# A change to a kernel

A Trainium2 kernel in raw Bass for eight cores. Each change is traced through the code before it is run; then its result is given, and at the end why.

## The inputs

From the reference program:

~~~python
D_MODEL = 1024
BATCH = 1
SEQ = 512
DEPTH = 1
PLE_DIM = 256
D_CONV = 512
CONV_A_WIDTH = 3
N_HEADS = 4
HEAD_K = 128
HEAD_V = 128
D_DN_K = N_HEADS * HEAD_K
D_DN_V = N_HEADS * HEAD_V
CONV_DN_WIDTH = 3
CHUNK = 64
D_FF = 4 * D_MODEL
EPS = 1e-6
SPLITS = (D_CONV, D_CONV, D_CONV, 2 * D_DN_K + D_DN_V, D_DN_V,
          N_HEADS, N_HEADS, N_HEADS, N_HEADS, D_MODEL, D_MODEL)
D_IN_PROJ = sum(SPLITS)
kernel_name = "hybrid_gated_conv_deltanet_encoder_block"
_drawn_inputs = setup_inputs
def setup_inputs(seed: int = 0) -> dict:
    key = jax.random.key(seed)
    ks = jax.random.split(key, 24)
    L = DEPTH
    f32 = jnp.float32
    def dense(k, fan_in, fan_out):
        return jax.random.normal(k, (L, fan_in, fan_out), f32) * fan_in ** -0.5
    def gain(k, n):
        return 1.0 + 0.02 * jax.random.normal(k, (L, n), f32)
    a_log_f = jnp.log(jax.random.uniform(ks[5], (L, N_HEADS), f32, 1.0, 16.0))
    a_log_b = jnp.log(jax.random.uniform(ks[6], (L, N_HEADS), f32, 1.0, 16.0))
    def dt_bias(k):
        u = jax.random.uniform(k, (L, N_HEADS), f32)
        dt = jnp.exp(u * (jnp.log(0.1) - jnp.log(0.001)) + jnp.log(0.001))
        return dt + jnp.log(-jnp.expm1(-dt))
    return {
        "x": jax.random.normal(ks[0], (BATCH, SEQ, D_MODEL), f32),
        "p": jax.random.normal(ks[1], (DEPTH, BATCH, SEQ, PLE_DIM), f32),
        "g_mix": gain(ks[2], D_MODEL),
        "w_in": dense(ks[3], D_MODEL, D_IN_PROJ),
        "conv_a": jax.random.normal(ks[4], (L, CONV_A_WIDTH, D_CONV), f32) * CONV_A_WIDTH ** -0.5,
        "conv_qkv": jax.random.normal(ks[7], (L, CONV_DN_WIDTH, 2 * D_DN_K + D_DN_V), f32) * CONV_DN_WIDTH ** -0.5,
        "a_log_f": a_log_f,
        "a_log_b": a_log_b,
        "dt_bias_f": dt_bias(ks[8]),
        "dt_bias_b": dt_bias(ks[9]),
        "g_dn_norm": gain(ks[10], HEAD_V),
        "w_a_out": dense(ks[11], D_CONV, D_MODEL),
        "w_dn_out": dense(ks[12], D_DN_V, D_MODEL),
        "w_o": dense(ks[13], D_MODEL, D_MODEL),
        "g_ffn": gain(ks[14], D_MODEL),
        "w_ff1": dense(ks[15], D_MODEL, D_FF),
        "w_ff2": dense(ks[16], D_FF, D_MODEL),
        "g_ple": gain(ks[17], D_MODEL),
        "w_ple_gate": dense(ks[18], D_MODEL, D_MODEL),
        "w_ple_proj": dense(ks[19], PLE_DIM, D_MODEL),
        "g_final": 1.0 + 0.02 * jax.random.normal(ks[20], (D_MODEL,), f32),
    }
def setup_inputs(seed=0):
    import zlib
    import numpy as np
    out = dict(_drawn_inputs(seed))
    spreads = {}
    factors = {'g_mix': 2.929,
     'a_log_f': 24.317,
     'g_dn_norm': 35.199,
     'g_ffn': 13.674,
     'g_ple': 200.0,
     'g_final': 25.949,
     'dt_bias_f': 51.32,
     'w_ple_gate': 24.48,
     'p': 8.0,
     'w_ple_proj': 8.0}
    for name, (base, spread) in spreads.items():
        noise = np.random.default_rng([zlib.crc32(name.encode()), seed]).standard_normal(out[name].shape)
        drawn = base * np.exp(spread * noise) if base else spread * noise
        out[name] = __import__('jax').numpy.asarray(drawn.astype(out[name].dtype))
    for name, factor in factors.items():
        out[name] = (out[name] * factor).astype(out[name].dtype)
    return out
~~~

## The kernel

This version passes the check below. Parts that the changes do not touch are left out, as marked.

~~~python
from contextlib import ExitStack
import numpy as np
import concourse.bass as bass
from concourse import mybir
ALU = mybir.AluOpType
ACT = mybir.ActivationFunctionType
F32 = mybir.dt.float32
F32R = mybir.dt.float32r
P = 128
N_CORES = 8
SEQ = 512
D = 1024
KD = D // P
H = 4
C = 64
CW = C + 2
CH = SEQ // C
XC = CH * CW
# ... lines 19 to 24 left out
DIRS = 2
D_FF = 4 * D
EPS = 1e-6
OWN = slice(C, P)
# ... lines 29 to 34 left out
SLAB = 2048
PW = 512
KS = SLAB // PW
KV_SLABS = 4
KV_TILES = 2 * KV_SLABS
# ... lines 40 to 63 left out
C_GMIX, C_GFFN, C_GPLE, C_GFIN = 0, 8, 16, 24
# ... lines 65 to 76 left out
M_ID = 0
# ... lines 78 to 135 left out
def make_schedule():
# ... lines 137 to 164 left out
    last = [("kv", H + 3, k) for k in range(KD)]
# ... lines 166 to 168 left out
    is_unit = lambda st: st[0] in ("kv", "unit", "halo")
# ... lines 170 to 181 left out
    upto(("kv", H, KD - 1))
    s += [("key_factors",), ("key_roots",), ("make_k", 0), ("make_k", 1)]
    upto(("kv_norm", H))
    s += [("split", H + 2), ("seed",), ("level", 1), ("first_inverse",), *(("kv", H + 1, k) for k in range(KD)),
          ("kv_norm", H + 1), *(("kv", H + 2, k) for k in range(KD)), ("split", H + 3)]
# ... lines 187 to 200 left out
    upto(("tokens", KV_TILES - 1))
# ... lines 202 to 221 left out
    s += rest
    s += [*job_units(pg)[:5], ("row_norm", 1), *job_units(pg)[5:], ("evac", pg)]
    return s + [("final",)]
# ... lines 225 to 230 stand in the diff
for _n, _step in enumerate(SCHEDULE):
    if _step[0] in ("unit", "halo"):
        _mms = (unit_matmuls if _step[0] == "unit" else halo_matmuls)(*_step[1:])
        for _i, _at in enumerate(_mms):
            LAST_USE[AT_SLAB[_at][0]] = _n, _i, _step, len(_mms)
            if AT_SLAB[_at][0] not in LOADS:
                LOADS.append(AT_SLAB[_at][0])
ENDS_AT = {}
for _s, (_n, _i, _step, _len) in sorted(LAST_USE.items(), key=lambda item: item[1][:2]):
    _j = _step[1]
    if _i == _len - 1 and not any(st[0] == _step[0] and st[1] == _j for st in SCHEDULE[_n + 1:]):
        SLAB_END[_s] = "job", _j
    else:
        SLAB_END[_s] = "used", _ended
# ... lines 245 to 251 stand in the diff
for _s in LOADS:
    _at = min(FREE_FROM)
    FREE_FROM.remove(_at)
    _, SLOT[_s], FREED_BY[_s] = _at
    USE[_s] = sum(SLOT[_o] == SLOT[_s] for _o in SLOT) - 1
    _last = LAST_USE[_s][0] if _s >= KV_SLABS else \
        SCHEDULE.index(("split", 2 * _s + 1) if _s else ("first_split", 1, 1))
    FREE_FROM.append((_last, SLOT[_s], _s))
def encoder_block(nc, x_in, x_own, p_own, stream, cols_in, masks_in, out):
    with ExitStack() as ctx:
        def sb(name, shape, dt=F32, stack=ctx):
            return stack.enter_context(nc.sbuf_tensor(name, shape, dt))
        def sem(name):
            return ctx.enter_context(nc.semaphore(name))
        ring_a = sb("ring_a", [P, SLOTS_A, SLAB])
# ... lines 267 to 269 left out
        ones = sb("ones", [P, P])
        n_own = sb("n_own", [P, KD, CW])
        p_t = sb("p_t", [P, 2, C])
        h_t = sb("h_t", [P, KD, C])
        h_tok = sb("h_tok", [P, PW])
# ... lines 275 to 281 left out
        beta = sb("beta", [P, NB, DIRS * H])
# ... lines 283 to 298 left out
        ring_c = sb("ring_c", [P, 2, SLAB])
        yx = sb("yx", [P, 2, GROUPS, GB, H, C])
        y, ax = yx[:, 0], yx[:, 1]
        a_wide = sb("a_wide", [P, SLAB])
        z_wide = sb("z_wide", [P, SLAB])
        own_decay = sb("own_decay", [P, H, C])
        first = ExitStack()
        xn = sb("xn", [P, KD, XC], F32, first)
        n_hi = sb("n_hi", [P, KD, XC], F32R, first)
        n_lo = sb("n_lo", [P, KD, XC], F32R, first)
        kv_hi = sb("kv_hi", [P, 2, SLAB // 2], F32R, first)
        kv_lo = sb("kv_lo", [P, 2, SLAB // 2], F32R, first)
        sq_x = sb("sq_x", [P, 1 + SQ_BUFS, XC], F32, first)
        rs = sb("rs", [P, 2, XC], F32, first)
        first.close()
        ring_b = sb("ring_b", [P, SLOTS_B, SLAB])
# ... lines 315 to 320 left out
        mixed = sb("mixed", [P, KD, C])
        sig = sb("sig", [P, 2, H, C])
        sig_d = sb("sig_d", [P, KD, C])
        ple = sb("ple", [P, KD, C])
# ... lines 325 to 327 left out
        q_sb = mixed[:].rearrange("p k n -> p (k n)")[:, 0:H * CW].rearrange("p (i n) -> p i n", n=CW)
        c_sb = ple[:, 0:H]
        halo_t = sig_d[:].rearrange("p k n -> p (k n)")[:, 0:KD * HALO_M].rearrange("p (k n) -> p k n", n=HALO_M)
# ... lines 331 to 358 left out
        o_acc, w_end, state = (by_head(k_lin, i) for i in (0, 1, 3))
        states = (state, w_end)
        o_junk = w_end
        merged, hg, out_sb = (k_lin[:, i * PW:(i + 1) * PW].rearrange("p (k n) -> p k n", n=C) for i in range(3))
# ... lines 363 to 369 stand in the diff
        extra = ctx.enter_context(nc.psum_tensor("extra", [P, 4, PW], F32))
        ident = masks[:, M_ID:M_ID + P]
        incl, strict, halves = (
            [masks[:, at + d * P:at + (d + 1) * P] for d in range(2)] for at in (M_INCL, M_STRICT, M_HALF))
        fold = masks[:, M_FOLD:M_FOLD + C]
        inc64 = [masks[:, M_INC64 + d * C:M_INC64 + (d + 1) * C] for d in range(DIRS)]
        off = [masks[:, M_OFF + l * C:M_OFF + (l + 1) * C] for l in range(LEVELS)]
        dirs = masks[:, M_DIR:M_DIR + NB * C].rearrange("p (b n) -> p b n", b=NB)
        in_half = [off[GROW][:, (1 - h) * Q:(1 - h) * Q + 1] for h in range(2)]
        x_in_s = [sem(f"x_landed{i}") for i in range(4)]
# ... lines 380 to 385 stand in the diff
        nown_s, nhi_s, nlo_s, w16_s, spread_s, kvn_s, head_s = (sem(n) for n in (
            "own_norm_made", "input_hi_made", "input_lo_made", "small_weights_scaled", "rstd_copied", "kv_normed",
            "head0_landed"))
# ... lines 389 to 396 stand in the diff
        kk_s, gap_s, gev_s, join_s, x_s, xt_s, tri_s = (by_group(n) for n in (
            "kk_done", "gap_done", "gap_copied", "x_joined", "x_made", "x_turned", "xt_widened"))
        ident32_s, seed_s, n_s, krun_s = (sem(n) for n in (
            "ident32_made", "seed_made", "level_made", "decayed_keys_made"))
        gx_s = by_group("gates_spread")
        scol_s, trix_s, ownx_s = sem("scan_columns_made"), sem("scan_inverse"), sem("own_inverse")
        maps_s, wmap_s, umap_s, link_s, smap_s = (sem(n) for n in (
            "maps_done", "w_map_made", "u_map_made", "links_done", "step_map_made"))
        step_s, sta_s, std_s, kept_s = (sem(n) for n in (
            "step_done", "state_made_by_scalar", "state_made_by_vector", "state_kept"))
        qkp_s, qkd_s, oqk_s = sem("own_qk_done"), sem("own_qk_decayed"), sem("own_qk_masked")
        rows_s, orow_s, oqp_s, oq_s, oin_s, oc_s, odiag_s = (sem(n) for n in (
            "own_rows_done", "own_rows_made", "own_q_done", "own_q_made", "own_o_done", "own_o_copied",
            "own_rstd_diagonal"))
        osq_s, omean_s, oroot_s, orstd_s, oturn_s, yd_s = (sem(n) for n in (
            "o_squared", "o_mean", "o_root", "o_rstd", "o_turned", "y_dn_made"))
        used_s, job_s, evac_s, turned_s = (sem(n) for n in (
            "slab_used", "job_done", "job_copied", "job_turned"))
        halo_s, qin_s, bxin_s, bx_s, ya_s, hres_s = (sem(n) for n in (
            "halo_made", "q_in", "bx_in", "bx_made", "ya_made", "residual_added"))
        fin_s = [sem(f"turned_read{i}") for i in range(2)]
        qtap_s, qs_s, qsq_s, gated_s, dmul_s, hadd_s, hg_s, hsq_s = (sem(n) for n in (
            "q_convolved", "q_silu", "q_squared", "a_gated", "merged", "ple_added", "residual_scaled",
            "residual_squared"))
        relu_s = sem("relu_made")
        htok_s, xturn_s, xtok_s, psig_s, fdiag_s, fturn_s = (sem(n) for n in (
            "token_residual_added", "x_own_turned", "x_own_copied", "ple_gate_made",
            "final_diagonal", "final_turned"))
        rsum_s, rvar_s, rroot_s, rrstd_s = (sem(n) for n in ("row_summed", "row_variance", "row_root", "row_rstd"))
        fsum_s, fvar_s, froot_s, done_s = (sem(n) for n in ("final_summed", "final_variance", "final_root",
                                                            "out_made"))
        dv_s, pl_s = sem("vector_steps"), sem("pool_steps")
        gate_x = (y, ax)
        def slab(s):
            r = SLOT[s]
            if r < SLOTS_A:
                return ring_a[:, r]
            if r < SLOTS_A + SLOTS_B:
                return ring_b[:, r - SLOTS_A]
            return late_slots[r - SLOTS_A - SLOTS_B]
        def wait_slab(eng, s):
            eng.wait_ge(slab_s[SLOT[s]], 16 * (USE[s] + 1))
        def residual_job(j):
            return JOBS[j][0][0] in ("wo", "f2")
        def wait_read(eng, j):
            if residual_job(j):
                eng.wait_ge(hres_s, 2 * sum(residual_job(i) for i in range(j + 1)))
            else:
                n = TURNS.index(j)
# ... lines 446 to 448 left out
        def tokens_of(j):
            return tok_sb[:, TURNS.index(j) % 2, :]
        def columns(t, c):
            return t[:, c * (PW // 2):(c + 1) * (PW // 2)]
        def kv_weights(i):
            return slab(i // 2).rearrange("p (k n) -> p k n", k=KD)[:, :, (i % 2) * P:(i % 2 + 1) * P]
# ... lines 455 to 459 left out
        def by_depth(t, i):
            return t[:, i % 2, :].rearrange("p (k n) -> p k n", k=KD)
        def depths(h):
            return slice(h * H, (h + 1) * H)
        def kv_psum(i):
            return dense[:, 2 * (i % 2):2 * (i % 2) + 2, 0:XC // 2]
# ... lines 466 to 478 left out
        def spread_over(m):
            return m.unsqueeze(1).unsqueeze(1).broadcast_to([P, GB, H, C])
# ... lines 481 to 484 left out
        def quarter(t):
            return slice(t * Q, (t + 1) * Q)
        def level_masked(eng, l):
            return eng.tensor_tensor(n_wide[l % 2], a_sets, off[l].unsqueeze(1).broadcast_to([P, SH, C]), ALU.mult)
        def small_cols(at, n):
            return cols[:, at:at + n]
        def over(col, n):
            return col.unsqueeze(len(col.shape)).broadcast_to([*col.shape, n])
        def over_group(m, p=slice(0, P), n=GH):
            return m[p].unsqueeze(1).broadcast_to([p.stop - p.start, n, C])
# ... lines 495 to 498 left out
        def half(e):
            return slice(e * C, (e + 1) * C)
        def heads_of(t):
            return t.rearrange("p (h n) -> p h n", h=H)
        def turned(j):
            return dense[:, 2 + TURNS.index(j) % 2, :]
        def turned_pair(j):
            return turned(j).rearrange("p (i e n) -> p i e n", i=H, e=2)
        def by_block(t):
            return t.rearrange("p (e i) n -> p i e n", e=2)
        def tiles(a, i):
            return a[:, i * H:(i + 1) * H, :]
        block = ctx.enter_context(nc.Block())
        @block.sync
# ... lines 513 to 519 stand in the diff
                elif by == "maps":
                    sp.wait_ge(maps_s, NB + 1)
                elif by == "scan":
                    sp.wait_ge(step_s, 5)
                elif by is not None and by < KV_SLABS:
                    for i in (2 * by, 2 * by + 1):
                        wait_split(sp, i)
# ... lines 527 to 533 stand in the diff
            for i in range(4):
                sp.dma_start(xn[:, 2 * i:2 * i + 2, :], x_in[:, 2 * i:2 * i + 2, :]).then_inc(x_in_s[i], 16)
                if i == 0:
                    sp.dma_start(first, from_first).then_inc(head_s, 16)
                elif i == 1:
                    sp.dma_start(second, from_second).then_inc(slab_s[SLOT[0]], 16)
            sp.dma_start(masks[:, 0:P], masks_in[:, 0:P]).then_inc(ident_s, 16)
            load(1)
            sp.dma_start(masks[:, P:], masks_in[:, P:N_KEPT]).then_inc(masks_in_s, 16)
            sp.dma_start(h_t[:], x_own).then_inc(own_in_s, 16)
            sp.dma_start(p_t[:], p_own).then_inc(p_in_s, 16)
            for s in LOADS[2:SLOTS_A]:
                load(s)
            for s in LOADS[SLOTS_A:]:
                load(s)
            for i in range(2):
                sp.wait_ge(done_s, i + 1)
                sp.dma_start(tiles(out, i), tiles(out_sb, i)).then_inc(out_s, 16)
            sp.wait_ge(out_s, 2 * 16)
        @block.tensor
        def _(pe):
            mm = nc.tensor.matmul
            def sums():
                pe.wait_ge(ones_s, 1)
                pe.wait_ge(ssq_s, KD - 1)
                for c in range(CH):
                    mm(extra[0:CW, 1, c:c + 1], sq_x[:, 0, c * CW:(c + 1) * CW], ones[:, 0:1], start=True, stop=True)
                for c in range(CH):
                    b, e = divmod(c, 2)
                    last = mm(extra[half(e), 1, CH + b:CH + b + 1], sq_x[:, 0, c * CW + 1:c * CW + 1 + C], ones[:, 0:1],
                              start=True, stop=True)
                last.then_inc(ssum_s, 1)
            def norm():
                pe.wait_ge(diag_s, 1)
                for a in range(2):
                    last = mm(extra[:, 2 + a, 0:XC // 2], ones[0:CW, :], rs[0:CW, 1, a * (XC // 2):(a + 1) * (XC // 2)],
                              start=True, stop=True)
                last.then_inc(rstd_s, 1)
            def kv(i, k):
# ... lines 573 to 576 left out
                elif k == 0:
                    wait_split(pe, i)
                    pe.wait_ge(kvn_s, i - 1)
                w = slice(k * P, (k + 1) * P)
                first_k, last_k = k == 0, k == KD - 1
                for a in range(2):
                    t = slice(a * (XC // 2), (a + 1) * (XC // 2))
                    o = kv_psum(i)[:, a, :]
                    mm(o, kv_hi[:, i % 2, w], n_hi[:, k, t], start=first_k, stop=False)
                    mm(o, kv_hi[:, i % 2, w], n_lo[:, k, t], start=False, stop=False)
                    last = mm(o, kv_lo[:, i % 2, w], n_hi[:, k, t], start=False, stop=last_k)
                if last_k:
                    last.then_inc(kv_s, 1)
            def small(k):
# ... lines 591 to 598 left out
                if k == KD - 1:
                    last.then_inc(ba_s, 1)
# ... lines 601 to 613 left out
            def gate_sums():
                pe.wait_ge(g_s, 1)
# ... lines 616 to 621 left out
            def decay(g):
                pe.wait_ge(gx_s[g], DIRS)
                if g == 0:
                    pe.wait_ge(bac_s, 1)
# ... lines 626 to 732 left out
            def own_qk_():
# ... lines 734 to 737 left out
                four(lambda h: extra[OWN, 0, HC + h:HC + h + 1], lambda h: q_sq[:, h, :], lambda h: ones[:, 0:1])\
                    .then_inc(qkp_s, 1)
            def rows():
                pe.wait_ge(umap_s, 2)
                mm(extra[:, 1, :], ones[OWN, :], own_diag_lin[OWN, :], start=True, stop=True).then_inc(rows_s, 1)
            def own_q_():
                pe.wait_ge(oqk_s, DIRS)
                pe.wait_ge(wmap_s, 2)
                for d, w in ((0, w_map[0]), (1, w_back)):
                    for h in range(H):
                        last = mm(extra[:, 0, (d * H + h) * C:(d * H + h + 1) * C], w[OWN, h, :], own_qk[OWN, d, h, :],
                                  start=True, stop=True)
                last.then_inc(oqp_s, 1)
            def own_out():
# ... lines 752 to 755 left out
                for h in range(H):
                    mm(o(h), own_qk[OWN, 0, h, :], v_tok[OWN, 0, h, :], start=h % 2 == 0, stop=False)
                    mm(o(h), own_qk[OWN, 1, h, :], u_back[OWN, h, :], start=False, stop=False)
# ... lines 759 to 762 left out
                for h in range(H):
                    last = mm(o(h), own_q_last[:, h, :], states[CH % 2][:, h, :], start=False, stop=h % 2 == 1)
# ... lines 765 to 772 left out
            def wait_source(what, i, k):
                if what == "pp":
                    pe.wait_ge(p_in_s, 16)
                elif what == "wa":
                    pe.wait_ge(ya_s, 1)
                elif what == "wd":
                    pe.wait_ge(yd_s, 1)
                elif what == "wo":
# ... lines 781 to 784 left out
                elif what == "f1":
                    pe.wait_ge(hg_s, k // H + 1)
                elif what == "f2":
                    wait_read(pe, job_at("f1", k // H // 2 * 2))
                elif what == "pg":
# ... lines 790 to 796 stand in the diff
                if j >= 2:
                    pe.wait_ge(evac_s, j - 1)
                else:
                    pe.wait_ge(kvn_s, KV_TILES - 1)
            def unit(j, k):
                what, i, nk = PANELS[PANEL_AT[JOBS[j][0]]]
                if k == 0:
                    wait_bank(j)
                    if j == 0:
                        pe.wait_ge(nown_s, 1)
# ... lines 807 to 810 left out
                for e, at in enumerate(unit_matmuls(j, k)):
                    x = src[:, at[1], 1:1 + C] if src is n_own else src[:, at[1], :]
                    last = mm(dense[half(e), j % 2, :], x, weights(*at), start=k == 0, stop=last_unit)
# ... lines 814 to 817 left out
            def halo(j, r):
# ... lines 819 to 823 left out
                last_r = (r + 1) * HALO_GROUPS == KD * (len(JOBS[j]) - 1)
                for n, (t, k) in enumerate(mms):
                    s, at = AT_SLAB[t, k]
                    last = mm(dense[n * HALO_M:(n + 1) * HALO_M, j % 2, :], halo_t[:, k, :],
                              slab(s)[:, at * PW:(at + 1) * PW], start=r == 0, stop=last_r)
# ... lines 829 to 832 left out
            def turn(j):
                pe.wait_ge(evac_s, j + 1)
                n_turn = TURNS.index(j)
                if n_turn >= 2:
                    wait_read(pe, TURNS[n_turn - 2])
                else:
                    pe.wait_ge(kvn_s, KV_TILES)
                kind = JOBS[j]
                for i in range(H):
                    src = tokens_of(j)[:, i * P:(i + 1) * P]
                    if kind[0] == "halo":
                        n = 2 * (len(kind) - 1)
                        last = mm(turned(j)[:, i * n:(i + 1) * n], src, (halo_sum if n == 2 else halo_sel)[:], start=True,
                                  stop=True)
                    elif len(kind) == 1:
                        last = mm(turned(j)[:, i * C:(i + 1) * C], src, fold, start=True, stop=True)
                    else:
                        last = nc.tensor.transpose(turned(j)[:, i * P:(i + 1) * P], src, ident)
                last.then_inc(turned_s, 1)
            def own_turn():
                pe.wait_ge(own_in_s, 16)
                pe.wait_ge(oturn_s, 1)
                for k in range(KD):
                    e, i = divmod(k, H)
                    last = mm(extra[half(e), 1, i * P:(i + 1) * P], h_t[:, k, :], ident, start=True, stop=True)
                last.then_inc(xturn_s, 1)
            def row_norm(r):
                pe.wait_ge(hsq_s, r + 1)
                for e in range(2):
# ... lines 862 to 876 stand in the diff
                     "step": step, "own_qk": own_qk_, "rows": rows, "own_q": own_q_, "own_out": own_out,
                     "o_turn": o_turn, "unit": unit, "halo": halo, "turn": turn, "own_turn": own_turn,
                     "row_norm": row_norm, "final": final}
            for what, *at in SCHEDULE:
# ... lines 881 to 883 left out
        def _(act):
            A = nc.scalar.activation
            def two_parts(j):
                if j == 0:
                    act.wait_ge(ones_s, 1)
                    A(rs[:, 1, 0:1], ones[:, 0:1], ACT.Sqrt)
# ... lines 890 to 893 left out
            def square(j):
                for k in (2 * j, 2 * j + 1):
                    if k > SQ_BUFS:
                        act.wait_ge(ssq_s, k - SQ_BUFS)
# ... lines 898 to 908 left out
            def norm():
                act.wait_ge(rstd_s, 1)
                A(in_banks(rs[:, 0, :]), extra[:, 2:4, 0:XC // 2], ACT.Copy).then_inc(spread_s, 1)
# ... lines 912 to 934 left out
            def gates_in():
                act.wait_ge(cols_in_s, 16)
                A(tiny[:, 5, 0:8], small_cols(C_ALOG, 8), ACT.Exp).then_inc(aexp_s, 1)
                act.wait_ge(bac_s, 1)
                A(beta[:], ba[:, :, 0:8], ACT.Exp, scale=-1.0).then_inc(bexp_s, 1)
                act.wait_ge(abs_s, 1)
                A(tiny[:, 1, :], tiny[:, 0, :], ACT.Exp, scale=-1.0).then_inc(exp_s, 1)
# ... lines 942 to 1008 left out
            def evac(j):
# ... lines 1010 to 1014 left out
                if what in DIRECT:
                    to, how = {"wa": (mixed_tok, ACT.Copy), "ga": (sig_tok, ACT.Sigmoid), "gd": (sigd_tok, ACT.Sigmoid),
# ... lines 1017 to 1023 left out
                    A(to, src, how).then_inc(evac_s, 1)
                    return
                if what == "pg":
                    act.wait_ge(rrstd_s, 2)
                    wait_read(act, job_at("f1", D_FF // PW - 1))
# ... lines 1029 to 1031 left out
                    for c in range(2):
                        act.wait_ge(hadd_s, c + 1)
# ... lines 1034 to 1041 left out
                else:
                    act.wait_ge(tok_s, KV_TILES - 1 + n)
# ... lines 1044 to 1057 left out
            def finish(j):
# ... lines 1059 to 1061 left out
                if what == "q_halo":
# ... lines 1063 to 1065 left out
                    act.wait_ge(kv_s, KV_TILES)
# ... lines 1067 to 1070 left out
                if what in ("wo", "f2"):
                    r = what == "f2"
                    act.wait_ge(htok_s, r + 1)
                    A(sq_tok, h_tok[:], ACT.Square, accum_out=row_sq[:, r:r + 1]).then_inc(hsq_s, 1)
                    return
                act.wait_ge(turned_s, TURNS.index(j) + 1)
                if what == "q":
                    A(q_sb[:, :, 1:1 + C], src[:, :, 0], ACT.Copy).then_inc(qin_s, 1)
                    A(c_sb, src[:, :, 1], ACT.Copy).then_inc(fin_s[TURNS.index(j) % 2], 1)
                elif what == "b":
                    A(b_sb[:, :, 1:1 + C], src[:, :, 0], ACT.Copy).then_inc(bxin_s, 1)
                elif what == "b_halo":
                    A(halo_sb[:], turned(j)[:, 0:4 * H].rearrange("p (i n) -> p i n", n=4), ACT.Copy)\
                        .then_inc(fin_s[TURNS.index(j) % 2], 1)
# ... lines 1085 to 1091 left out
                elif what == "z":
                    A(z_silu[:], turned(j)[:, 0:HC].rearrange("p (i n) -> p i n", n=C), ACT.Silu)\
                        .then_inc(fin_s[TURNS.index(j) % 2], 1)
# ... lines 1095 to 1106 left out
        def _(dve):
            V = nc.vector
            steps = [0]
            def link(ins):
                steps[0] += 1
                ins.then_inc(dv_s, 1)
                dve.wait_ge(dv_s, steps[0])
# ... lines 1114 to 1118 left out
            def two_parts(j):
                if j == 0:
                    dve.wait_ge(cols_in_s, 16)
                    w16 = cols[:, C_W16:C_W16 + KD * 16].rearrange("p (k n) -> p k n", k=KD)
                    V.tensor_tensor(w16, w16, over(small_cols(C_GMIX, KD), 16), ALU.mult).then_inc(w16_s, 1)
# ... lines 1124 to 1127 left out
            def square(j):
                for k in range(max(2 * j, 1), 2 * j + 2):
                    dve.wait_ge(sqx_s, k + 1)
                    if k > 1:
                        dve.wait_ge(ssq_s, k - 1)
                    V.tensor_tensor(sq_x[:, 0, :], sq_x[:, 0, :], sq_x[:, 1 + (k - 1) % SQ_BUFS, :], ALU.add)\
                        .then_inc(ssq_s, 1)
# ... lines 1135 to 1138 left out
            def roots():
                dve.wait_ge(ssum_s, 1)
                by_chunk = [rs[0:CW, 0, i * CH:(i + 1) * CH] for i in range(4)]
                by_block = [tiny[:, i, 0:NB] for i in (0, 1, 2, 4)]
                V.tensor_scalar(by_chunk[0], extra[0:CW, 1, 0:CH], 1.0 / D, EPS, ALU.mult, ALU.add)
                V.tensor_scalar(by_block[0], extra[:, 1, CH:CH + NB], 1.0 / D, EPS, ALU.mult, ALU.add).then_inc(var_s, 1)
# ... lines 1145 to 1147 left out
                V.tensor_tensor(rs[0:CW, 1, :].rearrange("p (c n) -> p c n", n=CW), over(by_chunk[3], CW),
                                ident[0:CW, 0:CW].unsqueeze(1).broadcast_to([CW, CH, CW]), ALU.mult).then_inc(diag_s, 1)
                link(rsqrt_steps(*by_block))
            def own_norm():
                for k in range(KD):
                    last = V.scalar_tensor_tensor(n_own[:, k, :], xn[:, k, CW:2 * CW], gain(k), rs[:, 0, CW:2 * CW],
                                                  ALU.mult, ALU.mult)
                last.then_inc(nown_s, 1)
# ... lines 1156 to 1165 left out
            def tokens(i):
# ... lines 1167 to 1170 left out
                V.tensor_tensor(v_tok[:, :, i - H, :], extra[:, 3, :].rearrange("p (b n) -> p b n", b=NB),
                                over(length, P), ALU.mult).then_inc(vcopy_s, 1)
# ... lines 1173 to 1176 left out
            def gates_in():
                dve.wait_ge(ba_s, 1)
                V.tensor_tensor(ba[:], extra[:, 0, 0:NB * 16].rearrange("p (b n) -> p b n", b=NB),
                                over(tiny[:, 4, 0:NB], 16), ALU.mult).then_inc(bac_s, 1)
                dve.wait_ge(bac_s, 1)
                al = gate[:].rearrange("p c n -> p (c n)")
                dt = small_cols(C_DTB, 8).unsqueeze(1).broadcast_to([P, NB, 8])
                link(V.tensor_tensor(gate[:], ba[:, :, 8:16], dt, ALU.add))
                V.scalar_tensor_tensor(tiny[:, 0, :], al, -1.0, al, ALU.mult, ALU.max).then_inc(abs_s, 1)
            def log_decays():
                al = gate[:].rearrange("p c n -> p (c n)")
                e, r, t, z = (tiny[:, i, :] for i in range(1, 5))
                dve.wait_ge(exp_s, 1)
                link(V.tensor_scalar(r, e, 2.0, None, ALU.add))
                link(V.reciprocal(t, r))
# ... lines 1192 to 1197 left out
                link(V.tensor_scalar(al, al, 0.0, None, ALU.max))
                link(V.scalar_tensor_tensor(al, r, 2.0, al, ALU.mult, ALU.add))
                dve.wait_ge(aexp_s, 1)
                ea = tiny[:, 5, 0:8].unsqueeze(1).broadcast_to([P, NB, 8])
# ... lines 1202 to 1208 stand in the diff
                V.tensor_scalar(sq, k_sq[:], EPS, None, ALU.add).then_inc(ksum_s, 1)
                dve.wait_ge(ksum_s, 1)
                link(V.reciprocal(inv_sq, sq))
                for d in range(DIRS):
                    last = V.tensor_tensor(c1[:, :, d, :], beta[:, :, d * H:(d + 1) * H],
                                           inv_sq.rearrange("p (c h) -> p c h", c=NB), ALU.mult)
                link(last)
                for d in range(DIRS):
                    last = V.tensor_tensor(minus_c1[:, d], c1[:, :, d, :], over(small_cols(C_ROW + d * NB, NB), H), ALU.mult)
# ... lines 1218 to 1221 left out
            def key_lengths():
                sq, root, rec, length = (k_cols[:, i, :] for i in range(4))
                dve.wait_ge(kroot_s, 1)
                link(V.reciprocal(rec, root))
# ... lines 1226 to 1228 left out
            def scan_columns():
                dve.wait_ge(ecol_s, 1)
                flags = lambda at, d, n: over(small_cols(at + d * n, n), H)
                for d in range(DIRS):
                    V.tensor_tensor(c1_end[:, d], c1[:, :, d, :], e_cols[:, 1, d], ALU.mult)
                    V.tensor_tensor(run[:, d], e_cols[:, 0, d], flags(C_RUN, d, NB), ALU.mult)
                    flag = small_cols(C_TOT + d * CH, CH).rearrange("p (e b) -> p e b", e=2)
                    V.tensor_tensor(total[:, d], e_cols[:, 2:4, d], over(flag, H), ALU.mult)
# ... lines 1237 to 1247 left out
            def spread(g):
                gates = gate[:, g * GB:(g + 1) * GB, 0:H]
                dve.wait_ge(g_s, 1)
                dve.wait_ge(masks_in_s, 16)
                V.tensor_tensor(gate_x[0][:, g], over(gates, C), inc64[0].unsqueeze(1).unsqueeze(1)
                                .broadcast_to([P, GB, H, C]), ALU.mult).then_inc(gx_s[g], 1)
# ... lines 1254 to 1259 left out
            def decay(g):
                dve.wait_ge(dexp_s, g + 1)
                if g == 0:
                    link(V.tensor_tensor(a_own, a_t[:, 0, 0], inc64[1].unsqueeze(1).broadcast_to([P, H, C]), ALU.mult))
                link(V.tensor_tensor(a_t[:, g], a_t[:, g], dirs[:, g * GB:(g + 1) * GB].unsqueeze(2)
                                     .broadcast_to([P, GB, H, C]), ALU.mult))
# ... lines 1266 to 1269 left out
            def seed():
# ... lines 1271 to 1274 left out
                V.tensor_tensor(xt_c, xt_c, ident32[:].unsqueeze(1).broadcast_to([P, SH, Q]), ALU.add).then_inc(seed_s, 1)
# ... lines 1276 to 1293 left out
            def cross2(g):
# ... lines 1295 to 1301 left out
                if g == 1:
                    dve.wait_ge(trix_s, GROUPS)
                    dve.wait_ge(kv_s, KV_TILES)
# ... lines 1305 to 1366 left out
            def o_norm():
# ... lines 1368 to 1374 left out
                x, root, t, to = (o_t[OWN, i, :] for i in range(1, 5))
# ... lines 1376 to 1378 left out
                rsqrt_steps(x, root, t, to).then_inc(orstd_s, 1)
                dve.wait_ge(orstd_s, 1)
                V.tensor_tensor(o_diag[OWN], over(to, C), over_group(fold, OWN, H), ALU.mult).then_inc(odiag_s, 1)
# ... lines 1382 to 1393 left out
            def finish(j):
# ... lines 1395 to 1397 left out
                if what == "q_halo":
                    dve.wait_ge(turned_s, TURNS.index(j) + 1)
                    dve.wait_ge(qin_s, 1)
                    V.tensor_copy(q_sb[:, :, 0:CW:CW - 1], turned(j)[:, 0:2 * H].rearrange("p (i n) -> p i n", n=2))\
                        .then_inc(fin_s[TURNS.index(j) % 2], 1)
                    wait_read(dve, j)
                    taps = lambda n: over(small_cols(C_CONVQ + n * 3 * H, H), C)
# ... lines 1405 to 1407 left out
                elif what == "b":
                    dve.wait_ge(turned_s, TURNS.index(j) + 1)
                    dve.wait_ge(bxin_s, 1)
                    V.tensor_tensor(bx[:, :, 1:1 + C], b_sb[:, :, 1:1 + C], src[:, :, 1], ALU.mult)\
                        .then_inc(fin_s[TURNS.index(j) % 2], 1)
                elif what == "b_halo":
# ... lines 1414 to 1417 left out
                elif what == "wd":
                    dve.wait_ge(turned_s, TURNS.index(j) + 1)
                    V.tensor_copy(tiles(merged, 0), src[:, :, 0]).then_inc(dmul_s, 1)
                    V.tensor_copy(tiles(merged, 1), src[:, :, 1]).then_inc(fin_s[TURNS.index(j) % 2], 1)
                elif what in ("wo", "f2"):
                    dve.wait_ge(turned_s, TURNS.index(j) + 1)
# ... lines 1424 to 1426 left out
                    for i in range(2):
                        V.tensor_tensor(tiles(h_t, i), tiles(h_t, i), src[:, :, i], ALU.add).then_inc(hres_s, 1)
# ... lines 1429 to 1433 left out
                elif what == "f1":
                    n = kind[0][1] // 2
                    dve.wait_ge(relu_s, n + 1)
                    V.tensor_tensor(by_block(hid[:, n * KD:(n + 1) * KD, :]), relu[n % 2][:].rearrange("p e i n -> p i e n"),
                                    src, ALU.mult).then_inc(fin_s[TURNS.index(j) % 2], 1)
            def evac(j):
                what = JOBS[j][0][0]
                if what == "wa":
                    wait_direct(dve, "wa")
                    V.tensor_tensor(mixed_tok, mixed_tok, sig_tok, ALU.mult).then_inc(gated_s, 1)
                elif what == "wd":
                    dve.wait_ge(job_s, j + 1)
                    dve.wait_ge(turned_s, TURNS.index(j) - 1)
                    wait_direct(dve, "gd")
                    dve.wait_ge(gated_s, 1)
                    link(V.tensor_tensor(sigd_tok, dense[:, j % 2, :], sigd_tok, ALU.mult))
                    V.tensor_tensor(tokens_of(j), sigd_tok, mixed_tok, ALU.add).then_inc(evac_s, 1)
                elif what == "pg":
                    wait_direct(dve, "pp")
                    dve.wait_ge(hsq_s, 2)
                    for c in range(2):
                        dve.wait_ge(psig_s, c + 1)
                        link(V.tensor_tensor(columns(sig_tok, c), columns(sig_tok, c), columns(ple_tok, c), ALU.mult))
                        V.tensor_tensor(columns(fin_tok, c), columns(h_tok, c), columns(sig_tok, c), ALU.add)\
                            .then_inc(hadd_s, 1)
            def row_norm(r):
                dve.wait_ge(rsum_s, r + 1)
                x, root, q = (row_t[:, i:i + 1] for i in range(3))
                V.tensor_scalar(x, extra[:, 0, 0:1], 1.0 / D, EPS, ALU.mult, ALU.add).then_inc(rvar_s, 1)
# ... lines 1463 to 1479 stand in the diff
                     "key_factors": key_factors, "key_lengths": key_lengths, "scan_columns": scan_columns, "spread": spread,
                     "decay": decay, "kk": kk, "make_k": make_k,
                     "seed": seed, "level": level, "grow": grow, "join": join, "cross": cross, "cross2": cross2, "maps": maps,
                     "links": links, "base": base, "step": state_made, "own_qk": own_qk_, "rows": rows, "own_q": own_q_,
                     "o_norm": o_norm, "o_turn": o_turn, "finish": finish, "evac": evac, "row_norm": row_norm,
                     "final": final}
            for what, *at in SCHEDULE:
# ... lines 1487 to 1489 left out
        def _(pool):
            G = nc.gpsimd
            steps = [0]
            def link(ins):
                steps[0] += 1
                ins.then_inc(pl_s, 1)
                pool.wait_ge(pl_s, steps[0])
            def two_parts(j):
                if j == 0:
                    G.memset(ones[:], 1.0).then_inc(ones_s, 1)
# ... lines 1500 to 1502 left out
            def spread(g):
                pool.wait_ge(g_s, 1)
                pool.wait_ge(masks_in_s, 16)
                gates = gate[:, g * GB:(g + 1) * GB, H:2 * H]
                G.tensor_tensor(gate_x[1][:, g], over(gates, C), inc64[1].unsqueeze(1).unsqueeze(1)
                                .broadcast_to([P, GB, H, C]), ALU.mult).then_inc(gx_s[g], 1)
            def finish(t):
                if JOBS[t][1:2] != (("b", 0),):
                    return
                def tap(to, j):
                    link(G.tensor_tensor(to, bx[:, :, j:j + C], over(small_cols(C_CONVA + j * H, H), C), ALU.mult))
# ... lines 1514 to 1521 left out
            def halo_make():
                pool.wait_ge(kv_s, KV_TILES)
                pool.wait_ge(conv_s, KV_TILES - 1)
                pool.wait_ge(nown_s, 1)
# ... lines 1526 to 1533 left out
            for what, *at in SCHEDULE:
# ... lines 1535 to 1586 left out
def kernel(**inputs):
# ... lines 1588 to 1596 left out
    def part(at, n=PW):
# ... lines 1598 to 1605 left out
    stream = np.concatenate([heads(k_at), heads(v_at),
# ... lines 1607 to 1611 left out
    for at, name in ((C_GMIX, "g_mix"), (C_GFFN, "g_ffn"), (C_GPLE, "g_ple"), (C_GFIN, "g_final")):
# ... lines 1613 to 1616 left out
    for at, f, b in ((C_ALOG, "a_log_f", "a_log_b"), (C_DTB, "dt_bias_f", "dt_bias_b")):
# ... lines 1618 to 1624 left out
    for core in range(N_CORES):
# ... lines 1626 to 1639 left out
~~~

## The check

Each version is built for the chip and then run in the instruction-level simulator with its race detector on. The run must end, and the outputs must be finite and agree with the reference within bounds. A version can fail by a data race, a semaphore race, a deadlock, NaN or inf, wrong values, a read of memory that it has not written, or a refusal by the build. The simulator fills memory that was never written with NaN and refuses most reads of bytes that still belong to an earlier tile. The race detector takes semaphore waits and drains, with what follows from them, as order. Queue order serves between TensorE's matmuls and transposes, except in the row-tile case below; on another engine it does not order a compute instruction's write after an earlier compute instruction's read, whatever the distance. It also counts as data races, when nothing orders them, two engines on one PSUM bank and 32-partition quadrant, reads included; two matmuls from different row tiles of one tiling mode into one bank and quadrant; and two Pool instructions in which different Q7 cores both read or both write the same 16 partitions, the cores being counted from each operand's start partition. A wait on an engine's compute instruction covers its earlier compute instructions. Most reads of SBUF or PSUM bytes last written under another tensor's name are refused, padding included.

## Change 1, to the kernel above

~~~diff
--- before.py
+++ after.py
@@ -225,6 +225,7 @@
 SCHEDULE = make_schedule()
 SLOTS_A, SLOTS_B, SLOTS_C = 5, 7, 5
 SLOTS = SLOTS_A + SLOTS_B + SLOTS_C
+INPUT_SLOTS = KD * XC // SLAB
 LOADS = list(range(KV_SLABS))
 LAST_USE, SLAB_END = {}, {}
 _ended = 0
@@ -245,7 +246,8 @@
         ENDS_AT[_step, _i] = _ended
         _ended += 1
 FREE_FROM = [(-1, i, None) for i in range(SLOTS_A)]
-FREE_FROM += [(SCHEDULE.index(("kv", KV_TILES - 1, KD - 1)), SLOTS_A + i, "kv") for i in range(SLOTS_B)]
+FREE_FROM += [(SCHEDULE.index(("small", KD - 1)), SLOTS_A + i, "input") for i in range(INPUT_SLOTS)]
+FREE_FROM += [(SCHEDULE.index(("kv", KV_TILES - 1, KD - 1)), SLOTS_A + i, "kv") for i in range(INPUT_SLOTS, SLOTS_B)]
 FREE_FROM += [(SCHEDULE.index(("cross2", GROUPS - 1)), SLOTS_A + SLOTS_B + i, "inverse") for i in range(3)]
 FREE_FROM += [(SCHEDULE.index(("maps", NB - 1)), SLOTS - 2, "maps"), (SCHEDULE.index(("step", 4)), SLOTS - 1, "scan")]
 SLOT, FREED_BY, USE = {}, {}, {}
@@ -363,7 +365,7 @@
         fin_tok = k_lin[:, 3 * PW:4 * PW]
         mixed_tok, sigd_tok, ple_tok = (t[:].rearrange("p k n -> p (k n)") for t in (mixed, sig_d, ple))
         sig_tok = sig[:].rearrange("p e i n -> p (e i n)")
-        sq_tok, diag_tok = out_sb[:].rearrange("p k n -> p (k n)"), mixed_tok[:, 0:P]
+        sq_tok, rstd_tok = out_sb[:].rearrange("p k n -> p (k n)"), sigd_tok[0:C, 0:C]
         o_diag = own_x[:, 0]
         yd = w_end[:, :, 0:C]
         dense = ctx.enter_context(nc.psum_tensor("dense", [P, 4, PW], F32))
@@ -380,6 +382,7 @@
         own_in_s, p_in_s, cols_in_s, masks_in_s, ident_s = (sem(n) for n in (
             "x_own_landed", "p_landed", "cols_landed", "masks_landed", "ident_landed"))
         slab_s = [sem(f"slab_landed{i}") for i in range(SLOTS)]
+        last_s = [sem(f"last_quarter_landed{i}") for i in range(KS - 1)]
         ones_s, out_s = sem("ones_made"), sem("out_stored")
         sqx_s, ssq_s, ssum_s, var_s, root_s, diag_s, rstd_s = (sem(n) for n in (
             "x_squared", "squares_added", "squares_summed", "variance_made", "root_made", "rstd_diagonal", "rstd_spread"))
@@ -389,8 +392,8 @@
         fhi_s, flo_s, khi_s, klo_s, kv_s, tap_s, conv_s, silu_s = (sem(n) for n in (
             "first_hi_made", "first_lo_made", "kv_hi_made", "kv_lo_made", "kv_tile_done", "centre_tap", "kv_convolved", "kv_silu"))
         tok_s, kcopy_s, vcopy_s, ksq_s = (sem(n) for n in ("kv_turned", "k_copied", "v_copied", "k_squared"))
-        ba_s, bac_s, bexp_s, beta_s, aexp_s, abs_s, exp_s, g_s = (sem(n) for n in (
-            "small_done", "small_copied", "beta_exp", "beta_made", "a_exp", "alpha_abs", "alpha_exp", "gate_made"))
+        ba_s, bac_s, bexp_s, aexp_s, abs_s, exp_s, g_s = (sem(n) for n in (
+            "small_done", "small_copied", "beta_exp", "a_exp", "alpha_abs", "alpha_exp", "gate_made"))
         gsum_s, ecol_s, ksum_s, kroot_s = (sem(n) for n in ("gate_summed", "decay_columns", "k_sq_made", "k_root"))
         dsum_s, dexp_s, owndec_s = (sem(n) for n in ("decay_summed", "decay_made", "own_decay_made"))
         by_group = lambda name: [sem(f"{name}{g}") for g in range(GROUPS)]
@@ -513,7 +516,11 @@
         def _(sp):
             def load(s):
                 by = FREED_BY[s]
-                if by == "kv":
+                if by == "input":
+                    sp.wait_ge(ba_s, 1)
+                    sp.wait_ge(nown_s, 1)
+                    sp.wait_ge(ssq_s, KD - 1)
+                elif by == "kv":
                     sp.wait_ge(kv_s, KV_TILES)
                 elif by == "inverse":
                     sp.wait_ge(trix_s, GROUPS)
@@ -527,7 +534,12 @@
                 elif by is not None:
                     what, n = SLAB_END[by]
                     sp.wait_ge(job_s if what == "job" else used_s, n + 1)
-                sp.dma_start(slab(s), stream[s]).then_inc(slab_s[SLOT[s]], 16)
+                if s == LOADS[-1]:
+                    for i in range(KS):
+                        at = slice(i * PW, (i + 1) * PW)
+                        sp.dma_start(slab(s)[:, at], stream[s][:, at]).then_inc([*last_s, slab_s[SLOT[s]]][i], 16)
+                else:
+                    sp.dma_start(slab(s), stream[s]).then_inc(slab_s[SLOT[s]], 16)
             sp.dma_start(cols[:], cols_in).then_inc(cols_in_s, 16)
             (first, second), (from_first, from_second) = (
                 [t[:, i * (SLAB // 2):(i + 1) * (SLAB // 2)] for i in range(2)] for t in (slab(0), stream[0]))
@@ -790,7 +802,9 @@
                     pe.wait_ge(hg_s, k // H + 3)
             def weights(t, k):
                 s, at = AT_SLAB[t, k]
-                if at == 0:
+                if s == LOADS[-1] and at < KS - 1:
+                    pe.wait_ge(last_s[at], 16)
+                elif at == (KS - 1 if s == LOADS[-1] else 0):
                     wait_slab(pe, s)
                 return slab(s)[:, at * PW:(at + 1) * PW]
             def wait_bank(j):
@@ -862,15 +876,18 @@
                     last = mm(extra[half(e), 0, 0:1], fold, row_sq[:, r:r + 1], start=True, stop=True)
                 last.then_inc(rsum_s, 1)
             def final():
+                for c in range(2):
+                    pe.wait_ge(hadd_s, c + 1)
+                    for i in (2 * c, 2 * c + 1):
+                        last = nc.tensor.transpose(extra[:, 2, i * P:(i + 1) * P], fin_tok[:, i * P:(i + 1) * P], ident)
+                    last.then_inc(fturn_s, 1)
                 pe.wait_ge(hsq_s, 4)
                 for e in range(2):
                     for c in range(2):
                         last = mm(extra[half(e), 0, 1:2], fold, row_sq[:, 2 + c:3 + c], start=c == 0, stop=c == 1)
                 last.then_inc(fsum_s, 1)
                 pe.wait_ge(fdiag_s, 1)
-                for i in range(H):
-                    last = mm(extra[:, 2, i * P:(i + 1) * P], fin_tok[:, i * P:(i + 1) * P], diag_tok, start=True, stop=True)
-                last.then_inc(fturn_s, 1)
+                mm(extra[:, 3, 0:C], ones[0:C, :], rstd_tok, start=True, stop=True).then_inc(rstd_s, 1)
             parts = {"sums": sums, "norm": norm, "kv": kv, "small": small, "tokens": tokens, "gate_sums": gate_sums,
                      "decay": decay,
                      "kk": kk, "grow": grow, "join": join, "cross": cross, "cross2": cross2, "maps": maps, "links": links, "base": base,
@@ -1202,7 +1219,7 @@
                 V.scalar_tensor_tensor(gate[:], gate[:], -1.0, ea, ALU.mult, ALU.mult).then_inc(g_s, 1)
                 dve.wait_ge(bexp_s, 1)
                 link(V.tensor_scalar(beta[:], beta[:], 1.0, None, ALU.add))
-                V.reciprocal(beta[:], beta[:]).then_inc(beta_s, 1)
+                link(V.reciprocal(beta[:], beta[:]))
             def key_factors():
                 dve.wait_ge(ksq_s, NB * H)
                 sq, inv_sq = k_cols[:, 0, :], k_cols[:, 4, :]
@@ -1463,17 +1480,24 @@
                 dve.wait_ge(rroot_s, r + 1)
                 rsqrt_steps(x, root, q, row_t[:, 4 + r:5 + r]).then_inc(rrstd_s, 1)
             def final():
+                def scaled(c):
+                    dve.wait_ge(fturn_s, c + 1)
+                    at = slice(2 * c, 2 * c + 2)
+                    gains = small_cols(C_GFIN, KD).rearrange("p (e i) -> p i e", e=2)
+                    return V.tensor_tensor(by_block(mixed[:])[:, at], extra[:, 2, :].rearrange("p (i e n) -> p i e n", i=H, e=2)
+                                           [:, at], over(gains[:, at], C), ALU.mult)
+                scaled(0)
                 dve.wait_ge(fsum_s, 1)
                 x, root, q, to = (row_t[:, i:i + 1] for i in (0, 1, 2, 6))
                 V.tensor_scalar(x, extra[:, 0, 1:2], 1.0 / D, EPS, ALU.mult, ALU.add).then_inc(fvar_s, 1)
+                scaled(1)
                 dve.wait_ge(froot_s, 1)
                 link(rsqrt_steps(x, root, q, to))
-                V.tensor_scalar(diag_tok, ident, to, None, ALU.mult).then_inc(fdiag_s, 1)
-                dve.wait_ge(fturn_s, 1)
-                turned_out = extra[:, 2, :].rearrange("p (i e n) -> p i e n", i=H, e=2)
+                V.tensor_scalar(rstd_tok, ident[0:C, 0:C], to[0:C], None, ALU.mult).then_inc(fdiag_s, 1)
+                dve.wait_ge(rstd_s, 2)
                 for i in range(2):
-                    V.tensor_tensor(tiles(out_sb, i), turned_out[:, :, i], over(small_cols(C_GFIN + i * H, H), C), ALU.mult)\
-                        .then_inc(done_s, 1)
+                    V.tensor_tensor(tiles(out_sb, i), tiles(mixed, i), extra[:, 3, 0:C].unsqueeze(1).broadcast_to([P, H, C]),
+                                    ALU.mult).then_inc(done_s, 1)
             parts = {"two_parts": two_parts, "square": square, "first_split": first_split, "roots": roots,
                      "own_norm": own_norm, "split": split, "kv_norm": kv_norm,
                      "kv_conv": kv_conv, "tokens": tokens, "gates_in": gates_in, "log_decays": log_decays,
~~~

### Trace

1. The hunks, in the diff's order.
 - Schedule constants: `INPUT_SLOTS = KD * XC // SLAB` is new. `FREE_FROM` now frees the first `INPUT_SLOTS` slots of `ring_b` at `("small", KD - 1)` under the tag "input", and the rest at the last kv unit.
 - `diag_tok` (in `mixed_tok`) gives way to `rstd_tok = sigd_tok[0:C, 0:C]`.
 - Semaphores: `last_s`, three of them, is added and `beta_s` removed.
 - Sync `load`: an "input" branch with three waits, and four quarter DMAs for `LOADS[-1]`.
 - PE `weights`: waits per quarter for the last slab.
 - PE `final`: four transposes into `extra` bank 2, in two pairs, each pair raising `fturn_s`; then a sum matmul into bank 0; then one matmul into bank 3 that raises `rstd_s`.
 - Vector `log_decays`: `link` in place of `beta_s`.
 - Vector `final`: `scaled(0)` and `scaled(1)` read bank 2 into `mixed`; `rstd_tok` is built; the output is `mixed` times bank 3.

2. Slots. XC = 8·66 = 528, so KD·XC = 4224 words per partition and `INPUT_SLOTS` = 4224 // 2048 = 2. Two slots are 16384 bytes. `xn` is 16896 bytes and is the first tensor of the `first` stack. `ring_b` is allocated after `first.close()`, so slots 5 and 6 should lie within `xn` if the stack returns to the same base. Does an "input" load overwrite a live `xn`?
 - `ssq_s` at KD - 1 = 7 covers the squares, because each vector add waited `sqx_s`.
 - `nown_s` covers `own_norm`, which reads `xn[:, k, CW:2 * CW]`, and the earlier vector instructions.
 - `ba_s` comes with the last small matmul and covers earlier PE work with the waits that PE passed.
 The bodies of `small` and parts of `two_parts` and `kv` are left out, so whether every reader that makes `n_hi` and `n_lo` is covered cannot be read off completely. No printed line shows an uncovered reader.

3. Does the new load order block SP? The kv slabs 0 to 3 are in `LOADS` first and take ring_a slots, as the five slots freed at -1 sort first. `ba_s`, `nown_s` and `ssq_s` need the input, the small weights and early kv work, none of it in a slab of slot 5 or later. In `min(FREE_FROM)` the slot numbers in the list are distinct, so the mixed third fields are never compared. This closes.

4. The last slab. The increments list is `[*last_s, slab_s[SLOT[s]]]`: quarters 0, 1 and 2 raise `last_s[0..2]` to 16, and quarter 3 raises the slot's semaphore by 16, so `wait_slab` at `16 * (USE[s] + 1)` still counts right. In `weights`, `at` = 0 waits `last_s[0]`, `at` = 2 waits `last_s[2]`, and `at` = 3 waits the slab. Each quarter has its own semaphore, so no early engine completions of one DMA can fill another's count. A halo matmul reads `slab(s)` without `weights`, but the schedule ends with the units of `pg`, which go through `weights`, so the last first-used slab belongs there. This closes.

5. `beta_s`. `link(V.reciprocal(beta[:], beta[:]))` raises `dv_s` and waits for it, so `key_factors` reads finished bytes on the same engine. The printed waits of `key_factors` name `ksq_s` and `ksum_s`, not `beta_s`. Semaphores: two more in all; the printed ones count about 156 against the 256 on the core, of which some are reserved. This closes.

6. `final` on PE, first trip, c = 0. `pe.wait_ge(hadd_s, 1)`, then transposes for i = 0 and 1 write `extra[:, 2, 0:256]` from `fin_tok` columns 0 to 255, exactly the first column half that the vector `evac` of `pg` made. The second one raises `fturn_s` to 1. Trip c = 1: `pe.wait_ge(hadd_s, 2)`, then i = 2 and 3 write `extra[:, 2, 256:512]`, and `fturn_s` becomes 2. Operands are legal: fp32 input, fp32 PSUM output, `ident` 128 by 128.

7. `final` on the vector engine. `scaled(0)` waits `fturn_s` at 1 and reads `extra[:, 2, ...]` with `at` = 0:2, which is columns 0 to 255 of bank 2 on all 128 partitions. `extra` is `[P, 4, PW]` in F32, so index 2 is one 2 KiB bank of 512 words. Both column halves share it, and both accesses touch all four quadrants.

8. Question: does anything keep PE's second pair away from `scaled(0)`? PE's only wait between the pairs is `pe.wait_ge(hadd_s, c + 1)` with c = 1. The increment that meets it is the second `.then_inc(hadd_s, 1)` in the vector `evac`, issued before `scaled(0)` on the vector queue. So the wait orders PE's second pair after vector work that precedes `scaled(0)`, never after `scaled(0)` itself. In the other direction `scaled(0)` waits for `fturn_s` 1, the end of the first pair only; `fturn_s` 2 is asked for only in `scaled(1)`. Neither order exists.

9. Could disjoint columns excuse it? The Trainium skill's PSUM page says that two engines on one bank and quadrant collide whether they touch the same bytes or disjoint columns, with a TensorE write against a VectorE read among the pairs. The check counts that as a data race. The pair is therefore unordered on every schedule: PE writing `extra[:, 2, 256:512]` and the vector engine reading `extra[:, 2, 0:256]`. In time they are also near: after the second `hadd_s`, PE runs its second pair just as the vector engine reaches `scaled(0)`.

10. The rest of `final`. Layout: `by_block(mixed[:])[:, at]`, the PSUM view and `over(gains[:, at], C)` are all [P, 2, 2, 64], with feature block e·4 + i in each, so the gains match. `rstd_tok` is a 64 by 64 diagonal; `ones[0:C, :]` as the stationary operand spreads rstd of token n over 128 partitions into bank 3. `rstd_s` was 1 after `norm` and becomes 2 here, so `dve.wait_ge(rstd_s, 2)` is met only by this matmul. That wait also follows `fdiag_s`, which covers the writes of `mixed`. The output instruction has one tensor input from PSUM. The sum matmul in bank 0 is read after `fsum_s`. These close.

11. Weighing. The arithmetic, waits and slot bookkeeping show no other fault; the "input" reuse rests partly on left-out readers. The certain fault is in bank 2 of `extra`: splitting the transposes into two pairs lets the vector engine read one half of a bank while PE writes the other, with no wait between them. The forecast is a data race by PSUM bank conflict.

Verdict before the run: it fails with a data race (chance of passing: 4 in 100).

### Result

The version failed with a data race.

~~~text
PsumBankConflict: PSUM bank conflict (core 0): PE WRITE(extra) and the earlier DVE READ(extra) both use PSUM bank 6, partitions 0-31, and nothing orders them: the earlier instruction is DVE instruction #266 and engine PE is only synchronized with DVE instructions through #265.
Prior Instruction I-2879 : DVE TensorTensor wait:S[final_turned]>=1 out=[dt.float32@mixed_set:[[512, 128], [64, 2], [256, 2], [1, 64]]] in=[dt.float32@extra_set+1024:[[2048, 128], [1, 256]], dt.float32@cols_set+24:[[265, 128], [1, 2], [4, 2], [0, 64]]] op=AluOpType.mult 
Current Instruction I-1974 :  PE Matmult wait:S[ple_added]>=2 out=[dt.float32@extra_set+1280:[[2048, 128], [1, 128]]] in=[dt.float32@masks_set:[[1728, 128], [1, 128]], dt.float32@k_t_set+1792:[[2048, 128], [1, 128]]] start_tensor_calc=True stop_tensor_calc=True is_transpose=True tile_size=(128, 128) tile_position=(0, 0) 
~~~

## Trying a fix

Step 8 found it. PSUM bank 6 is `extra` bank 2; DVE instruction #266 is `scaled(0)`, reading from word 1024. I-1974 is transpose i = 2, writing at 1280 after `ple_added` 2, which covers DVE only through #265. A separate bank keeps the overlap; a wait would remove it.

~~~diff
--- before.py
+++ after.py
@@ -880,5 +880,5 @@
                     pe.wait_ge(hadd_s, c + 1)
                     for i in (2 * c, 2 * c + 1):
-                        last = nc.tensor.transpose(extra[:, 2, i * P:(i + 1) * P], fin_tok[:, i * P:(i + 1) * P], ident)
+                        last = nc.tensor.transpose(extra[:, 2 + c, i * P:(i + 1) * P], fin_tok[:, i * P:(i + 1) * P], ident)
                     last.then_inc(fturn_s, 1)
                 pe.wait_ge(hsq_s, 4)
@@ -1485,5 +1485,5 @@
                     at = slice(2 * c, 2 * c + 2)
                     gains = small_cols(C_GFIN, KD).rearrange("p (e i) -> p i e", e=2)
-                    return V.tensor_tensor(by_block(mixed[:])[:, at], extra[:, 2, :].rearrange("p (i e n) -> p i e n", i=H, e=2)
+                    return V.tensor_tensor(by_block(mixed[:])[:, at], extra[:, 2 + c, :].rearrange("p (i e n) -> p i e n", i=H, e=2)
                                            [:, at], over(gains[:, at], C), ALU.mult)
                 scaled(0)
~~~

The second pair now writes bank 3 while `scaled(0)` reads bank 2. The later rstd matmul also writes bank 3, but it waits for `fdiag_s`, raised after `scaled(1)` has read that bank. Columns stay the same and no bank is added. The remaining risk is an unprinted late reader of bank 3, now written earlier, or a fault hidden at the end of `final`. Both seem unlikely, since `hadd_s` 2 follows late vector and scalar work. Chance of passing: 88 in 100.

The patched version passed the check.

The run confirms that with the second pair and `scaled(1)` in bank 3 the reported conflict is gone, and that reusing that bank for the rstd matmul passes the check; the patched version was not run on a chip. The patch cures the fault and adds no wait. It keeps the overlap and every part of the change. The forecast's unprinted late reader of bank 3 did not show.

## Why change 1 failed

The deciding rule is in the check's text and in the Trainium skill's PSUM page: two engines on one bank and quadrant need an order between them, reads included, even at disjoint columns.

A chip could be harmed: the PSUM page measured TensorE writes against VectorE reads, disjoint columns included, as `PSUM_COLLISION` when the two streams overlap in time, with mostly wrong data for the colliding reads. Not run on a chip here.

Before the change, one `fturn_s` increment followed all four matmuls, and the vector engine read afterwards.

The trace in hindsight. The forecast and its cause were right. Steps 8 and 9 decided it, and they hold.

Step 2 rested on the left-out bodies of `small`, `two_parts` and `kv`; the base of `ring_b` was assumed. Step 4 inferred from the schedule's end that the last slab belongs to `pg`. The patched version keeps the early slab loads, the quarter loads and the `beta_s` removal and passes, which settles those doubts for the check only.

To carry over. When a PE result is split so that another engine starts on the first part, check that the parts lie in different PSUM banks or different 32-partition quadrants, or that PE's next write waits for that engine's read rather than for its earlier work.
